# A change to a kernel

A Trainium2 kernel in raw Bass for eight cores. Each change is traced through the code before it is run; then its result is given, and at the end why.

## The inputs

From the reference program:

~~~python
D_MODEL = 1024
BATCH = 16
SEQ = 2048
DEPTH = 1
N_HEADS = 8
N_KV_HEADS = 2
HEAD_DIM = 64
Q_WIDTH = N_HEADS * HEAD_DIM
KV_WIDTH = N_KV_HEADS * HEAD_DIM
ROPE_THETA = 500000.0
ROT_FRACTION = 4
IDX_HEADS = 8
IDX_DIM = 64
IDXQ_WIDTH = IDX_HEADS * IDX_DIM
TOPK_MAX = 256
Q_BLOCK = 128
CONV_DIM = 512
CONV_WIDTH = 3
N_BRANCHES = 2
IN_SPLIT_SIZES = (Q_WIDTH, KV_WIDTH, KV_WIDTH, IDXQ_WIDTH, IDX_DIM, IDX_HEADS,
                  CONV_DIM, CONV_DIM, CONV_DIM, N_BRANCHES * D_MODEL)
IN_WIDTH = Q_WIDTH + 2 * KV_WIDTH + IDXQ_WIDTH + IDX_DIM + IDX_HEADS + 3 * CONV_DIM + N_BRANCHES * D_MODEL
N_GROUPS = 4
EXPERTS_PER_GROUP = 8
N_EXPERTS = N_GROUPS * EXPERTS_PER_GROUP
EXPERT_TOPK = 2
D_EXPERT = 512
EXPERT_BLOCK = 128
LN_EPS = 1e-5
DEEPNORM_ALPHA = (2 * DEPTH) ** 0.25
DEEPNORM_BETA = (8 * DEPTH) ** -0.25
def setup_inputs(seed: int = 0) -> dict:
    key = jax.random.key(seed)
    ks = jax.random.split(key, 20)
    nrm = jax.random.normal
    L = DEPTH
    v_lo = Q_WIDTH + KV_WIDTH
    v_hi = v_lo + KV_WIDTH
    w_in = nrm(ks[1], (L, D_MODEL, IN_WIDTH), jnp.float32) * D_MODEL ** -0.5
    w_in = w_in.at[:, :, v_lo:v_hi].multiply(DEEPNORM_BETA)
    return {
        "x": nrm(ks[0], (BATCH, SEQ, D_MODEL), jnp.float32),
        "w_in": w_in,
        "gate_bias": 0.01 * nrm(ks[2], (L, N_BRANCHES * D_MODEL), jnp.float32),
        "w_attn_up": nrm(ks[3], (L, Q_WIDTH, D_MODEL), jnp.float32) * Q_WIDTH ** -0.5 * DEEPNORM_BETA,
        "w_conv_up": nrm(ks[4], (L, CONV_DIM, D_MODEL), jnp.float32) * CONV_DIM ** -0.5 * DEEPNORM_BETA,
        "conv_w": nrm(ks[5], (L, CONV_WIDTH, CONV_DIM), jnp.float32) * CONV_WIDTH ** -0.5,
        "w_out": nrm(ks[6], (L, D_MODEL, D_MODEL), jnp.float32) * D_MODEL ** -0.5 * DEEPNORM_BETA,
        "ln1_g": 1.0 + 0.02 * nrm(ks[7], (L, D_MODEL), jnp.float32),
        "ln1_b": 0.02 * nrm(ks[8], (L, D_MODEL), jnp.float32),
        "router_group_w": nrm(ks[9], (L, D_MODEL, N_GROUPS), jnp.float32) * D_MODEL ** -0.5,
        "router_group_b": 0.01 * nrm(ks[10], (L, N_GROUPS), jnp.float32),
        "router_expert_w": nrm(ks[11], (L, N_GROUPS, D_MODEL, EXPERTS_PER_GROUP), jnp.float32) * D_MODEL ** -0.5,
        "router_expert_b": 0.01 * nrm(ks[12], (L, N_GROUPS, EXPERTS_PER_GROUP), jnp.float32),
        "w_gate_e": nrm(ks[13], (L, N_EXPERTS, D_MODEL, D_EXPERT), jnp.float32) * D_MODEL ** -0.5,
        "w_up_e": nrm(ks[14], (L, N_EXPERTS, D_MODEL, D_EXPERT), jnp.float32) * D_MODEL ** -0.5,
        "w_down_e": nrm(ks[15], (L, N_EXPERTS, D_EXPERT, D_MODEL), jnp.float32) * D_EXPERT ** -0.5 * DEEPNORM_BETA,
        "ln2_g": 1.0 + 0.02 * nrm(ks[16], (L, D_MODEL), jnp.float32),
        "ln2_b": 0.02 * nrm(ks[17], (L, D_MODEL), jnp.float32),
    }
~~~

## The kernel

This version passes the check below. Parts that the changes do not touch are left out, as marked.

~~~python
import numpy as np
import ml_dtypes
import concourse.bass as bass
import concourse.mybir as mybir
from contextlib import ExitStack
from concourse.bass_utils import run_bass_kernel_spmd
F32 = mybir.dt.float32
BF16 = mybir.dt.bfloat16
I32 = mybir.dt.int32
ALU = mybir.AluOpType
AF = mybir.ActivationFunctionType
AXX = mybir.AxisListType.X
# ... lines 13 to 18 left out
ALPHA = 2.0 ** 0.25
LN_EPS = 1e-5
# ... lines 21 to 27 stand in the diff
    at = [0] * len(parts)
    for _ in range(sum(n for _, n in parts)):
        k = min((k for k in range(len(parts)) if at[k] < parts[k][1]), key=lambda k: ((at[k] + 1) / parts[k][1], k))
        next(parts[k][0])
# ... lines 32 to 48 stand in the diff
        self.n = 0
    def up(self):
        self.n += 1
        return self.sem, 1
class Turn:
    def __init__(self):
        self.n = 0
    def take(self):
        self.n += 1
        return (self.n - 1) % 2
def index_steps(q):
    out = []
    for j in range(4 * (q % 4), 4 * (q % 4) + 4):
        length = 128 * (j + 1)
        for n in range((length + 511) // 512):
            for cp in range(4):
                out.append((j, n, cp, min(512, length - n * 512)))
    return out
def index_base(q):
    return sum(len(index_steps(k)) for k in range(q))
def tile_base(t):
    return index_base(t // 4) + sum(1 for s in index_steps(t // 4) if s[0] < t % NT)
# ... lines 71 to 82 stand in the diff
    return sum(rounds(k) - 1 for k in range(q))
def mask_groups(q):
    out = []
    for jq in range(4):
        j = 4 * (q % 4) + jq
        out += [(jq, g0, min(8, j + 1 - g0)) for g0 in range(0, j + 1, 8)]
    return out
# ... lines 90 to 98 stand in the diff
    EI = "ExternalInput"
    x_d = nc.dram_tensor("x", [2, S, D], F32, kind=EI)
# ... lines 101 to 118 left out
    xT_d = nc.dram_tensor("xT_scr", [8, 128, 8, 512], BF16, kind="Internal")
# ... lines 120 to 129 left out
    def sem(name):
        return nc.alloc_semaphore(name=name)
    whole = ExitStack()
    def sbuf(frame, name, shape, dtype):
        return frame.enter_context(nc.sbuf_tensor("s_" + name, list(shape), dtype))
    def psum(name, cols):
        return whole.enter_context(nc.psum_tensor("p_" + name, [128, cols], F32))
    P01, P23 = psum("P01", 1024), psum("P23", 1024)
    P4, P5, P6, P7 = psum("P4", 512), psum("P5", 512), psum("P6", 512), psum("P7", 512)
    PAB = (P01, P23)
    R = (P4[:, 0:512], P5[:, 0:512], P6[:, 0:512])
    YB = (P4[:, 0:512], P5[:, 0:512], P7[:, 0:512])
    Q = (P01[:, 0:512], P01[:, 512:1024], P23[:, 0:512], P23[:, 512:1024])
    consts = sbuf(whole, "consts", [128, 320], F32)
    ident_b = sbuf(whole, "ident_b", [128, 128], BF16)
# ... lines 145 to 152 left out
    fa = ExitStack()
    wtm = sbuf(fa, "wtm", [128, 8, 1352], BF16)
    cs_sb = sbuf(fa, "cs_sb", [128, 2, NT, 8], F32)
    xst = [sbuf(fa, f"xst{i}", [128, D], F32) for i in range(2)]
    xTt = [sbuf(fa, f"xTt{i}", [128, 8, 128], BF16) for i in range(2)]
    qq = [sbuf(fa, f"qq{i}", [128, 16, 64], BF16) for i in range(2)]
    rotq = [sbuf(fa, f"rotq{i}", [128, 16, 16], F32) for i in range(2)]
    kf = sbuf(fa, "kf", [128, 328], F32)
    kk1 = sbuf(fa, "kkone", [128, 3, 64], BF16)
    kk = [sbuf(fa, f"kk{i}", [128, 3, 2, 64], BF16) for i in range(2)]
    rt = [sbuf(fa, f"rt{i}", [128, 16, 8], F32) for i in range(4)]
    rk = [sbuf(fa, f"rk{i}", [128, 3, 8], F32) for i in range(4)]
    sc = [[sbuf(fa, f"sc{a}_{i}", [128, 128 * (9 + 4 * a + i)], F32) for i in range(4)] for a in range(2)]
# ... lines 166 to 175 stand in the diff
    rec = sbuf(fa, "rec", [128, 2, 4], F32)
    attn_tm = sbuf(fa, "attn_tm", [128, 4, 512], BF16)
    bst = [sbuf(fa, f"bst{i}", [128, 4, 4, 6], F32) for i in range(2)]
    mv = sbuf(fa, "mv", [128, 4, 2], F32)
    sd = sbuf(fa, "sd", [128, 4], F32)
    sa = sbuf(fa, "sa", [128, 2, 4], F32)
    am = sbuf(fa, "am", [128, 4], F32)
    wd = sbuf(fa, "wd", [128, 4], F32)
    lo4 = sbuf(fa, "lo4", [128, 4], F32)
    hs = sbuf(fa, "hs", [128, 16, 2, 4], F32)
    st8 = sbuf(fa, "st8", [128, 2, 4], F32)
    d8 = sbuf(fa, "d8", [128, 2, 4], F32)
    g4 = sbuf(fa, "g4", [128, 4], F32)
    cnt4 = sbuf(fa, "cnt4", [128, 4], F32)
    thr4 = sbuf(fa, "thr4", [128, 4], F32)
# ... lines 191 to 202 left out
    s_xTst = [sem(f"xT_stored{i}") for i in range(2)]
# ... lines 204 to 212 left out
    s_fta = sem("feat_a_copied")
# ... lines 214 to 220 stand in the diff
    s_thr = sem("count_targets_set")
# ... lines 222 to 230 left out
    s_mT = sem("mT_copied")
# ... lines 232 to 234 left out
    s_nrm = sem("attn_normalised")
    s_atr = sem("attn_transposed")
    s_aTc = sem("attnT_copied")
    s_aTst = sem("attnT_stored")
# ... lines 239 to 251 left out
    xTc = [sbuf(fb, f"xTc{i}", [128, 8, 512], BF16) for i in range(2)]
# ... lines 253 to 300 left out
    s_xTc = [sem(f"xT_loaded{i}") for i in range(2)]
# ... lines 302 to 382 left out
    PZ = ((P01[:, 0:512], P01[:, 512:1024]), (P23[:, 0:512], P23[:, 512:1024]), (P4[:, 0:512], P5[:, 0:512]), (P6[:, 0:512], P7[:, 0:512]))
# ... lines 384 to 398 stand in the diff
                u = take()
                P = PAB[u]
                if what == "X":
# ... lines 402 to 404 left out
                    for dc in range(8):
                        i = pe.transpose(P[:, dc * 128:(dc + 1) * 128], xst[t % 2][:, dc * 128:(dc + 1) * 128], ident_f)
                    i.then_inc(s_xtr, 1)
                    emptied[u] = [(s_xTa, t + 1), (s_xTd, t + 1)]
                elif what == "Q":
# ... lines 410 to 424 left out
                else:
# ... lines 426 to 431 left out
                    for c in range(8):
                        pe.transpose(bview(P)[:, c + 4 * (c // 4), :], q2[:, c * 128:(c + 1) * 128], ident_b[:])
                    for c in range(3):
                        i = pe.transpose(bview(P)[:, 12 + c, :], k2[:, c * 128:(c + 1) * 128], ident_b[:])
                    i.then_inc(s_tr2, 1)
                    emptied[u] = [(s_fta, t + 1), (s_ftd, t + 1)]
                yield
        def index(q):
            b = q // 4
            k0 = index_base(q)
            steps = index_steps(q)
            fi, fk = feat_i[q % 2], feat_k[b]
# ... lines 444 to 456 stand in the diff
                if k == 0:
                    pe.wait_ge(s_ftd, 4 * q + 4)
# ... lines 459 to 465 stand in the diff
            sum_heads(len(steps) - 1)
# ... lines 467 to 484 stand in the diff
            e0 = attn_base(q)
            n_s = 4 * c + 4
            fq, fk = feat_a[q % 4], feat_k[b]
            def weigh_values(hp, i):
                E = e0 + hp * n_s + i
# ... lines 490 to 495 stand in the diff
                            ins = pe.matmul(O[:, jj * 65:(jj + 1) * 65], lhsT=ebuf[E % 3][:, hh, jj * 128:(jj + 1) * 128],
                                            rhs=V_aug[b][:, i, hp // 2, :], start=(i == 0 and jj == 0),
                                            stop=(i == 4 * c + jj), skip_group_check=True)
                ins.then_inc(s_pv, 1)
            for hp in range(4):
                kvh = hp // 2
                for i in range(n_s):
                    off = max(0, i - 4 * c) * 128
                    u = take()
                    P = PAB[u]
                    if hp == 0 and i == 0:
                        pe.wait_ge(s_mT, mask_base(q + 1))
# ... lines 508 to 510 left out
                    pe.matmul(P[:, off:512], lhsT=fk[0:64, kvh, i * 128:(i + 1) * 128], rhs=fq[0:64, hp, off:512], start=True, stop=False)
                    pe.matmul(P[:, 512 + off:1024], lhsT=fk[64:128, kvh, i * 128:(i + 1) * 128], rhs=fq[64:128, hp, off:512], start=True, stop=False)
                    pe.matmul(P[:, off:512], lhsT=ident_b[:], rhs=mT[c % 2][:, i, off:512], start=False, stop=True)
                    pe.matmul(P[:, 512 + off:1024], lhsT=ident_b[:], rhs=mT[c % 2][:, i, off:512], start=False, stop=True).then_inc(s_s, 1)
                    emptied[u] = [(s_exp, e0 + hp * n_s + i + 1)]
                    if i > 0:
# ... lines 517 to 531 stand in the diff
                if k == 0:
                    pe.wait_ge(s_xTc[g % 2], 16 * (g // 2 + 1))
                    if g == 0:
                        pe.wait_ge(s_wfm, 48)
                        pe.wait_ge(s_exp, N_ATT)
                        pe.wait_ge(s_nrm, 32)
                        pe.wait_ge(s_aTc, 16)
                for r, col0 in ((0, k * 128), (1, 1024 + k * 128), (2, 512 + k * 128)):
# ... lines 540 to 544 left out
                    for dc in range(8):
                        ins = pe.matmul(Q[u % 4], lhsT=wfm[:, dc, col0:col0 + 128], rhs=xTc[g % 2][:, dc, :], start=(dc == 0), stop=(dc == 7))
# ... lines 547 to 679 left out
        def combine(ti):
# ... lines 681 to 692 left out
            for hf in range(2):
                pe.matmul(PZ[ti % 4][hf], lhsT=dgm[ti % 4][:, 0, :], rhs=Y0[ti % NBF][:, hf * 512:(hf + 1) * 512], start=False, stop=False)
# ... lines 695 to 701 stand in the diff
            for k in range(12):
# ... lines 703 to 713 left out
        for ex in range(NEXP):
# ... lines 715 to 723 left out
    def act_program(act):
        turn = Turn()
        def project(q):
            for what, tt in PROJECT:
                t = 4 * q + tt
                P = PAB[turn.take()]
                if what == "X":
                    act.wait_ge(s_xtr, t + 1)
                    if t >= 2:
                        act.wait_ge(s_projk, t - 1)
                        act.wait_ge(s_xTst[t % 2], 16 * (t // 2))
                    act.activation(out=xTt[t % 2][:, 0:4, :], in_=P[:, 0:512].rearrange("p (c t) -> p c t", t=128), func=AF.Copy).then_inc(s_xTa, 1)
                elif what == "Q":
                    v16 = P[:].rearrange("p (h d) -> p h d", d=64)
                    act.wait_ge(s_projq, t + 1)
                    if t >= 2:
                        act.wait_ge(s_tr2, t - 1)
                        act.wait_ge(s_ropeq, t - 1)
                    act.activation(out=rotq[t % 2][:], in_=v16[:, :, 0:16], func=AF.Copy)
                    act.activation(out=qq[t % 2][:, :, 16:64], in_=v16[:, :, 16:64], func=AF.Copy).then_inc(s_qcp, 1)
                elif what == "K":
                    act.wait_ge(s_projk, t + 1)
                    if t >= 1:
                        act.wait_ge(s_vwi, t)
                        act.wait_ge(s_kdup, t)
                    act.activation(out=kf[:], in_=P[:, 0:328], func=AF.Copy).then_inc(s_kcp, 1)
                else:
                    act.wait_ge(s_tr2, t + 1)
                    if tt == 0 and q >= 4:
                        act.wait_ge(s_aTst, 16 * (q - 3))
                    act.activation(out=feat_a[q % 4][:, :, tt * 128:(tt + 1) * 128], in_=bview(P)[:, 0:4, :], func=AF.Copy).then_inc(s_fta, 1)
                yield
        def index(q):
            k0 = index_base(q)
            steps = index_steps(q)
            def score_copy(k):
                j, n, cp, N = steps[k]
                if cp == 3:
# ... lines 762 to 770 stand in the diff
            score_copy(len(steps) - 1)
            yield
            yield
        def search(q):
            by_act = searched(q)[1]
            act.wait_ge(s_mom, q + 1)
            act.activation(out=sd[:], in_=mv[:, :, 1], func=AF.Sqrt).then_inc(s_sig, 1)
# ... lines 778 to 786 stand in the diff
                            act.wait_ge(s_st_ini, q + 1)
                            if q > 0:
                                act.wait_ge(s_mtr, mask_base(q))
                        else:
                            act.wait_ge(s_st, move_base(q) + it)
                        act.activation(out=mk[jq][:, 0:L], in_=sc[q % 2][jq][:, 0:L], func=AF.Sign, bias=st8[:, 1, jq:jq + 1], scale=1.0,
# ... lines 793 to 798 stand in the diff
                act.wait_ge(s_mtr, m + 1)
                if m == 0:
# ... lines 801 to 807 stand in the diff
        def attn(q):
            c = q % 4
            e0 = attn_base(q)
            n_s = 4 * c + 4
            for hp in range(4):
                for i in range(n_s):
                    P = PAB[turn.take()]
                    E = e0 + hp * n_s + i
                    off = max(0, i - 4 * c) * 128
                    act.wait_ge(s_s, E + 1)
                    if E >= 3:
                        act.wait_ge(s_pv, E - 2)
# ... lines 820 to 830 stand in the diff
                n = 4 * g + k
# ... lines 832 to 834 left out
                act.activation(out=cin2[k % 2][:], in_=Q[(3 * k) % 4], func=AF.Copy).then_inc(s_cin, 1)
# ... lines 836 to 843 left out
            act.activation(out=gA2[dmc % 2][:], in_=Q[0], func=AF.Sigmoid, bias=gb[:, dmc:dmc + 1], scale=1.0).then_inc(s_gA, 1)
# ... lines 845 to 847 left out
            act.activation(out=gC2[dmc % 2][:], in_=Q[1], func=AF.Sigmoid, bias=gb[:, 8 + dmc:9 + dmc], scale=1.0).then_inc(s_gC, 1)
        def back(g, k):
# ... lines 850 to 852 left out
            if 6 <= k < 10:
# ... lines 854 to 858 left out
                act.activation(out=hbf[4 * (g % 2) + jj][:], in_=ys[jj][:], func=AF.Copy).then_inc(s_hbf, 1)
                for hf in range(2):
# ... lines 861 to 864 left out
                    act.activation(out=hT[:, 4 * hf:4 * hf + 4, :], in_=R[v % 3].rearrange("p (c t) -> p c t", t=128), func=AF.Copy).then_inc(s_hT, 1)
# ... lines 866 to 871 left out
        def slots_copy(ex, st):
# ... lines 873 to 876 left out
            act.activation(out=xsT[ex % 2][:, :, st * 128:(st + 1) * 128], in_=bview(P6), func=AF.Copy).then_inc(s_xsT[0], 1)
        def gate(ex, fc):
# ... lines 879 to 882 left out
            act.activation(out=sg[fc % 2][:], in_=PAB[n % 2][:, 0:CAP], func=AF.Silu).then_inc(s_sg, 1)
        def y_copy(ex):
            for st in range(3):
                n = 3 * ex + st
                act.wait_ge(s_dn, 2 * n + 1)
                if n >= 3:
# ... lines 889 to 895 stand in the diff
            for k in range(12):
# ... lines 897 to 906 left out
        for ex in range(NEXP):
# ... lines 908 to 919 left out
    def dve_program(dve):
        step = Count(s_dv)
        turn = Turn()
        def project(q):
            for what, tt in PROJECT:
                t = 4 * q + tt
                P = PAB[turn.take()]
                if what == "X":
                    dve.wait_ge(s_xtr, t + 1)
                    if t >= 2:
                        dve.wait_ge(s_projk, t - 1)
                        dve.wait_ge(s_xTst[t % 2], 16 * (t // 2))
                    dve.tensor_copy(out=xTt[t % 2][:, 4:8, :], in_=P[:, 512:1024].rearrange("p (c t) -> p c t", t=128)).then_inc(s_xTd, 1)
                elif what == "T":
                    dve.wait_ge(s_tr2, t + 1)
                    if tt == 0 and q >= 2:
                        dve.wait_ge(s_qk, index_base(q - 1))
                    tok = slice(tt * 128, (tt + 1) * 128)
                    key = slice((t % NT) * 128, (t % NT + 1) * 128)
                    dve.tensor_copy(out=feat_i[q % 2][:, :, tok], in_=bview(P)[:, 8:12, :])
                    dve.tensor_copy(out=feat_k[q // 4][:, :, key], in_=bview(P)[:, 12:15, :]).then_inc(s_ftd, 1)
                yield
        def index(q):
            k0 = index_base(q)
            steps = index_steps(q)
            def moments(k):
                j, n, cp, N = steps[k]
                w = min(512, 128 * j - 512 * n)
                if cp == 3 and j >= 2 and w > 0:
                    dve.wait_ge(s_sc, (k0 + k) // 4 + 1)
                    dve.bn_stats(out=bst[q % 2][:, j % 4, n, :], in_=sc[q % 2][j % 4][:, n * 512:n * 512 + w]).then_inc(*step.up())
# ... lines 951 to 961 stand in the diff
            moments(len(steps) - 2)
            yield
            moments(len(steps) - 1)
            yield
        def search(q):
            c = q % 4
            by_dve, by_act = searched(q)
            n_it = rounds(q)
            def compare(it):
                dve.wait_ge(s_dv, step.n)
                dve.wait_ge(s_cnt, sign_base(q) + (it + 1) * len(by_act))
# ... lines 973 to 1008 left out
            yield
# ... lines 1010 to 1018 stand in the diff
                            dve.wait_ge(s_st_ini, q + 1)
                            if q > 0:
                                dve.wait_ge(s_mtr, mask_base(q))
                        else:
                            dve.wait_ge(s_st, move_base(q) + it)
                        dve.tensor_scalar(out=mk[jq][:, 0:L], in0=sc[q % 2][jq][:, 0:L], scalar1=st8[:, 0, jq:jq + 1], scalar2=None,
                                          op0=ALU.is_ge, op1=ALU.add, accum_out=cnt4[:, jq:jq + 1]).then_inc(*step.up())
# ... lines 1026 to 1029 left out
            dve.tensor_tensor(out=lo4[:], in0=st8[:, 0, :], in1=d8[:, 0, :], op=ALU.add).then_inc(*step.up())
            if c == 0:
# ... lines 1032 to 1037 stand in the diff
                    L = 128 * (4 * c + jq + 1)
                    if c == 0 and jq < 2:
                        dve.wait_ge(s_msk, 4 * q + jq + 1)
                        if q > 0:
                            dve.wait_ge(s_mtr, mask_base(q))
                    dve.tensor_scalar(out=mk[jq][:, 0:L], in0=sc[q % 2][jq][:, 0:L], scalar1=lo4[:, jq:jq + 1], scalar2=None,
# ... lines 1044 to 1046 left out
        def attn(q):
            n_s = 4 * (q % 4) + 4
            for hp in range(4):
                for i in range(n_s):
                    turn.take()
                    yield
                dve.wait_ge(s_pv, attn_base(q) + (hp + 1) * n_s)
                if hp == 0 and q >= 1:
                    dve.wait_ge(s_atr, 2 * q)
                if 4 * q + hp > 0:
                    dve.wait_ge(s_nrm, 4 * q + hp)
                for hh, O in ((0, P4), (1, P7)):
                    O3 = O[:, 0:260].rearrange("p (j d) -> p j d", d=65)
                    dve.reciprocal(out=rec[:, hh, :], in_=O3[:, :, 64]).then_inc(*step.up())
                dve.wait_ge(s_dv, step.n)
                for hh, O in ((0, P4), (1, P7)):
                    hd = 2 * hp + hh
                    O3 = O[:, 0:260].rearrange("p (j d) -> p j d", d=65)
                    ins = dve.tensor_tensor(out=attn_tm[:, :, hd * 64:(hd + 1) * 64], in0=O3[:, :, 0:64],
# ... lines 1066 to 1073 stand in the diff
                ycv = ycv2[k % 2]
                dve.wait_ge(s_cv, 12 * g + 3 * k + 2)
# ... lines 1076 to 1080 left out
                dve.tensor_tensor(out=u1[:, k, 2:514], in0=Q[(3 * k + 1) % 4], in1=cin2[k % 2][:], op=ALU.mult).then_inc(s_u, 1)
# ... lines 1082 to 1093 left out
                dve.tensor_tensor(out=convT[:, k, :], in0=Q[(3 * k + 2) % 4], in1=ycv[:], op=ALU.mult).then_inc(s_cT, 1)
# ... lines 1095 to 1101 left out
            dve.tensor_tensor(out=m12[dmc % 2][:], in0=Q[2], in1=gA2[dmc % 2][:], op=ALU.mult).then_inc(s_m1, 1)
            dve.wait_ge(s_ub, n + 1)
            dve.wait_ge(s_gC, n + 1)
            dve.tensor_tensor(out=m22[dmc % 2][:], in0=Q[3], in1=gC2[dmc % 2][:], op=ALU.mult).then_inc(s_m2, 1)
# ... lines 1106 to 1190 left out
        def ranked(g):
# ... lines 1192 to 1197 left out
            dve.tensor_tensor(out=base[:], in0=P7[:, 384:416], in1=base[:], op=ALU.add).then_inc(*step.up())
# ... lines 1199 to 1206 left out
        def slots_copy(ex):
# ... lines 1208 to 1211 left out
            dve.tensor_copy(out=xsT[ex % 2][:, :, 128:256], in_=bview(P6)).then_inc(s_xsT[1], 1)
        def hidden(ex, fc):
# ... lines 1214 to 1217 left out
            dve.tensor_tensor(out=hidT[ex % 2][:, fc, :], in0=PAB[n % 2][:, 512:512 + CAP], in1=sg[fc % 2][:], op=ALU.mult).then_inc(s_hid, 1)
# ... lines 1219 to 1252 left out
        dve.tensor_copy(out=ident_b[:], in_=ident_f).then_inc(s_ini_dve, 1)
        dve.memset(ones_b[:], 1.0)
        dve.tensor_copy(out=tri_b[:], in_=tri).then_inc(s_ini_dve, 1)
# ... lines 1256 to 1263 stand in the diff
            front(0, k)
# ... lines 1265 to 1275 left out
        for ex in range(NEXP):
# ... lines 1277 to 1289 left out
    def pool_program(pool):
# ... lines 1291 to 1294 left out
        def zero(zi):
            pool.dma_start(out=xs_d[zi * 128:(zi + 1) * 128, :], in_=zeros_d.ap()).then_inc(s_zero, 16)
# ... lines 1297 to 1306 left out
        def project(q):
            b = q // 4
            for what, tt in PROJECT:
                t = 4 * q + tt
                tb = t % NT
                if what == "K":
                    cosq, sinq = (cs_sb[:, a, tb, :].unsqueeze(1).to_broadcast([128, 16, 8]) for a in range(2))
                    cosk, sink = (cs_sb[:, a, tb, :].unsqueeze(1).to_broadcast([128, 3, 8]) for a in range(2))
                    k3 = kf[:, 0:192].rearrange("p (h d) -> p h d", d=64)
                    pool.wait_ge(s_qcp, t + 1)
                    if t == 0:
                        pool.wait_ge(s_cs, 32)
                    if t >= 1:
                        pool.wait_ge(s_ropeq, t)
                        pool.wait_ge(s_kdup, t)
                    rotate(rotq[t % 2][:], cosq, sinq, rt, qq[t % 2], s_ropeq)
                    pool.wait_ge(s_kcp, t + 1)
                    rotate(k3, cosk, sink, rk, kk1, s_pl)
                    step.n += 1
                    pool.tensor_copy(out=kk1[:, :, 16:64], in_=k3[:, :, 16:64]).then_inc(*step.up())
                    if t == 0:
                        pool.wait_ge(s_ini_pool, 1)
                    pool.tensor_copy(out=V_aug[b][:, tb, :, 0:64], in_=kf[:, 192:320].rearrange("p (h d) -> p h d", d=64))
                    pool.tensor_copy(out=wi_sb[b][:, tb, :], in_=kf[:, 320:328]).then_inc(s_vwi, 1)
                    pool.wait_ge(s_pl, step.n)
                    if t >= 2:
                        pool.wait_ge(s_tr2, t - 1)
                    pool.tensor_copy(out=kk[t % 2][:], in_=kk1[:].unsqueeze(2).to_broadcast([128, 3, 2, 64])).then_inc(s_kdup, 1)
                yield
        def index(q):
            b = q // 4
            k0 = index_base(q)
            steps = index_steps(q)
            def mask_future(k):
                j, n, cp, N = steps[k]
                if cp == 3 and (n + 1) * 512 >= 128 * (j + 1):
                    pool.wait_ge(s_sc, (k0 + k) // 4 + 1)
# ... lines 1344 to 1347 left out
            for k, (j, n, cp, N) in enumerate(steps):
                if j != last:
                    t = NT * b + j
                    pool.wait_ge(s_vwi, t + 1)
                    if t >= 2:
                        pool.wait_ge(s_mmd, tile_base(t - 1))
# ... lines 1354 to 1363 left out
            mask_future(len(steps) - 1)
            yield
        def search(q):
            by_dve = searched(q)[0]
            if q > 0:
                pool.wait_ge(s_mk, 4 * q - 3)
            for jq in range(4):
                L = 128 * (4 * (q % 4) + jq + 1)
                ins = pool.memset(thr4[:, jq:jq + 1], TOPK - 0.5 if jq in by_dve else 2.0 * TOPK - 1.0 - L)
            ins.then_inc(s_thr, 1)
            yield
            pool.wait_ge(s_h0, q + 1)
            for it in range(1, rounds(q)):
                ins = pool.tensor_scalar(out=hs[:, it, :, :], in0=hs[:, 0, :, :], scalar1=0.5 ** it, scalar2=0.0, op0=ALU.mult, op1=ALU.add)
            ins.then_inc(s_hs, 1)
# ... lines 1379 to 1391 stand in the diff
                    pool.wait_ge(s_cT, 4 * g)
# ... lines 1393 to 1429 left out
        for s in range(-2, 9):
# ... lines 1431 to 1447 stand in the diff
            for k in range(12):
# ... lines 1449 to 1468 left out
    def sp_program(sp):
# ... lines 1470 to 1473 left out
        def xT_store(t):
            sp.wait_ge(s_xTa, t + 1)
            sp.wait_ge(s_xTd, t + 1)
            sp.dma_start(out=xT_d[t // 4, :, :, (t % 4) * 128:(t % 4 + 1) * 128], in_=xTt[t % 2][:]).then_inc(s_xTst[t % 2], 16)
        def attn_store(q):
            sp.wait_ge(s_aTc, 2 * q + 2)
            sp.dma_start(out=attnT_d[:, :, q * 512:(q + 1) * 512], in_=feat_a[q % 4][:]).then_inc(s_aTst, 16)
# ... lines 1481 to 1486 left out
        def front(g, k):
            if k == 0:
# ... lines 1489 to 1496 stand in the diff
                    sp.dma_start(out=xTc[(g + 1) % 2][:], in_=xT_d[g + 1]).then_inc(s_xTc[(g + 1) % 2], 16)
# ... lines 1498 to 1528 left out
        sp.dma_start(out=consts[:], in_=const_d.ap()).then_inc(s_const, 16)
# ... lines 1530 to 1540 left out
                attn_store(s - 1)
        sp.wait_ge(s_mk, 32)
# ... lines 1543 to 1550 stand in the diff
        sp.dma_start(out=wout[:], in_=woutc_d.ap().rearrange("(c p) n -> p c n", p=128)).then_inc(s_wout, 16)
        sp.dma_start(out=ln1g[:], in_=lnp_d[0:1, :].partition_broadcast(128)).then_inc(s_bsm, 16)
        sp.dma_start(out=ln1b[:], in_=lnp_d[1:2, :].partition_broadcast(128)).then_inc(s_bsm, 16)
        sp.dma_start(out=wr[:], in_=wr_d.ap().rearrange("(c p) n -> p c n", p=128)).then_inc(s_bsm, 16)
# ... lines 1555 to 1562 stand in the diff
            if g == 7:
# ... lines 1564 to 1577 left out
        for ex in range(NEXP):
# ... lines 1579 to 1584 left out
        sp.dma_start(out=ln2g[:], in_=lnp_d[2:3, :].partition_broadcast(128)).then_inc(s_bsm, 16)
        sp.dma_start(out=ln2b[:], in_=lnp_d[3:4, :].partition_broadcast(128)).then_inc(s_bsm, 16)
# ... lines 1587 to 1605 left out
def _rope_tables():
    half = 8
# ... lines 1608 to 1648 left out
~~~

## The check

Each version is built for the chip and then run in the instruction-level simulator with its race detector on. The run must end, and the outputs must be finite and agree with the reference within bounds. A version can fail by a data race, a semaphore race, a deadlock, NaN or inf, wrong values, a read of memory that it has not written, or a refusal by the build. The simulator fills memory that was never written with NaN and refuses most reads of bytes that still belong to an earlier tile.

## Change 1, to the kernel above

~~~diff
--- before.py
+++ after.py
@@ -21,7 +21,7 @@
 TOPK = 256
 NEG = -1.0e30
 NBF = 8
-CASTS = (0, 1, 1, 2, 2, 2, 2, 2, 3, 3, 2)
+CASTS = (0, 0, 1, 1, 1, 2, 2, 2, 2, 2, 1)
 def bview(t, n=128):
     return t[:].bitcast(BF16).rearrange("p (c t) -> p c t", t=n)
 def weave(parts):
@@ -32,17 +32,21 @@
         at[k] += 1
     for part, _ in parts:
         assert next(part, "end") == "end"
-def stage(s, attn, index, search, project):
-    parts = []
+def stage(s, attn, index, search, mask, project):
+    first, output, second = [], [], []
     if 0 <= s - 1 < 8:
-        parts.append((attn(s - 1), attn_len(s - 1)))
+        first.append((attn(s - 1), attn_len(s - 1)))
+        output.append((mask(s - 1, True), 2))
+    if 0 <= s < 8:
+        first.append((search(s), search_len(s)))
+        second.append((mask(s, False), len(mask_groups(s)) + 1))
     if 0 <= s + 1 < 8:
-        parts.append((index(s + 1), len(index_steps(s + 1)) + 2))
-    if 0 <= s < 8:
-        parts.append((search(s), search_len(s)))
+        second.append((index(s + 1), len(index_steps(s + 1)) + 2))
     if 0 <= s + 2 < 8:
-        parts.append((project(s + 2), len(PROJECT)))
-    weave(parts)
+        second.append((project(s + 2), len(PROJECT)))
+    weave(first)
+    weave(output)
+    weave(second)
 class Count:
     def __init__(self, sem):
         self.sem = sem
@@ -71,12 +75,11 @@
 def attn_base(q):
     return sum(4 * (4 * (k % 4) + 4) for k in range(q))
 def attn_len(q):
-    return 4 * (4 * (q % 4) + 5) + 2
+    return 4 * (4 * (q % 4) + 5)
 def rounds(q):
     return 16 if q % 4 == 0 else 13
 def searched(q):
-    cols = [jq for jq in range(4) if 4 * (q % 4) + jq >= 2]
-    return cols[:len(cols) // 2], cols[len(cols) // 2:]
+    return ([2, 3], []) if q % 4 == 0 else ([0, 1], [2, 3]) if q % 4 == 1 else ([0, 1, 2], [3])
 def sign_base(q):
     return sum(rounds(k) * len(searched(k)[1]) for k in range(q))
 def move_base(q):
@@ -90,9 +93,9 @@
 def mask_base(q):
     return sum(len(mask_groups(k)) for k in range(q))
 def search_len(q):
-    return 2 + 2 * rounds(q) + 1 + len(mask_groups(q)) + 1
-PROJECT = (("X", 0), ("Q", 0), ("K", 0), ("X", 1), ("T", 0), ("Q", 1), ("K", 1), ("X", 2), ("T", 1), ("Q", 2), ("K", 2),
-           ("X", 3), ("T", 2), ("Q", 3), ("K", 3), ("T", 3))
+    return 2 + 3 * rounds(q) + 1
+PROJECT = (("X", 0), ("X", 1), ("Q", 0), ("K", 0), ("Q", 1), ("K", 1), ("X", 2), ("T", 0), ("Q", 2), ("K", 2), ("X", 3), ("T", 1),
+           ("Q", 3), ("K", 3), ("T", 2), ("T", 3))
 N_ATT = attn_base(8)
 def build_program():
     nc = bass.Bass("TRN2", target_bir_lowering=False, dynamic_dma_scratch_size=4096)
@@ -166,10 +169,10 @@
     feat_i = [sbuf(fa, f"feat_i{i}", [128, 4, 512], BF16) for i in range(2)]
     dg = [sbuf(fa, f"dg{i}", [128, 8, 128], BF16) for i in range(2)]
     rbuf = [sbuf(fa, f"rbuf{i}", [128, 2, 512], BF16) for i in range(3)]
-    feat_a = [sbuf(fa, f"feat_a{i}", [128, 4, 512], BF16) for i in range(4)]
     feat_k = [sbuf(fa, f"feat_k{i}", [128, 3, S], BF16) for i in range(2)]
     V_aug = [sbuf(fa, f"V_aug{i}", [128, NT, 2, 65], BF16) for i in range(2)]
     wi_sb = [sbuf(fa, f"wi_sb{i}", [128, NT, 8], F32) for i in range(2)]
+    feat_a = [sbuf(fa, f"feat_a{i}", [128, 4, 512], BF16) for i in range(4)]
     mk = [sbuf(fa, f"mk{i}", [128, 128 * (13 + i)], BF16) for i in range(4)]
     mT = [sbuf(fa, f"mT{i}", [128, 12 + 4 * i, 512], BF16) for i in range(2)]
     ebuf = [sbuf(fa, f"ebuf{i}", [128, 2, 512], BF16) for i in range(3)]
@@ -214,7 +217,8 @@
     s_ftd = sem("feat_i_and_k_copied")
     s_dg = sem("head_weights_on_diagonal")
     s_qk = sem("index_products")
-    s_relu = sem("relu_done")
+    s_relu_a = sem("relu_by_act")
+    s_relu_d = sem("relu_by_dve")
     s_mmd = sem("heads_summed")
     s_sc = sem("scores_copied")
     s_msk = sem("scores_masked")
@@ -384,15 +388,11 @@
     def pe_program(pe):
         turn = Turn()
         emptied = [[], []]
-        free_t = []
         def take():
             u = turn.take()
             for signal, n in emptied[u]:
                 pe.wait_ge(signal, n)
             return u
-        def take_t():
-            for signal, n in free_t:
-                pe.wait_ge(signal, n)
         def project(q):
             for what, tt in PROJECT:
                 t = 4 * q + tt
@@ -444,13 +444,20 @@
             def sum_heads(k):
                 j, n, cp, N = steps[k]
                 K = k0 + k
-                pe.wait_ge(s_relu, K + 1)
+                acc = (P5, P7)[K // 4 % 2]
+                if K % 2 == 0:
+                    pe.wait_ge(s_relu_a, K // 2 + 1)
+                else:
+                    pe.wait_ge(s_relu_d, K // 2 + 1)
                 if cp == 0:
                     pe.wait_ge(s_dg, NT * b + j + 1)
-                    if K >= 4:
-                        pe.wait_ge(s_sc, K // 4)
-                pe.matmul(P5[:, 0:N], lhsT=dg[j % 2][:, 2 * cp, :], rhs=rbuf[K % 3][:, 0, 0:N], start=(cp == 0), stop=False)
-                pe.matmul(P5[:, 0:N], lhsT=dg[j % 2][:, 2 * cp + 1, :], rhs=rbuf[K % 3][:, 1, 0:N], start=False, stop=(cp == 3)).then_inc(s_mmd, 1)
+                    if K >= 8:
+                        pe.wait_ge(s_sc, K // 4 - 1)
+                if k < 8 and cp == 0 and q >= 2:
+                    pe.wait_ge(s_nrm, 4 * q - 4)
+                    pe.wait_ge(s_aTc, 2 * q - 2)
+                pe.matmul(acc[:, 0:N], lhsT=dg[j % 2][:, 2 * cp, :], rhs=rbuf[K % 3][:, 0, 0:N], start=(cp == 0), stop=False)
+                pe.matmul(acc[:, 0:N], lhsT=dg[j % 2][:, 2 * cp + 1, :], rhs=rbuf[K % 3][:, 1, 0:N], start=False, stop=(cp == 3)).then_inc(s_mmd, 1)
             for k, (j, n, cp, N) in enumerate(steps):
                 u = take()
                 P = PAB[u]
@@ -459,7 +466,7 @@
                 tok = slice((j % 4) * 128, (j % 4 + 1) * 128)
                 pe.matmul(P[:, 0:N], lhsT=fi[0:64, cp, tok], rhs=fk[0:64, 2, n * 512:n * 512 + N], start=True, stop=True)
                 pe.matmul(P[:, 512:512 + N], lhsT=fi[64:128, cp, tok], rhs=fk[64:128, 2, n * 512:n * 512 + N], start=True, stop=True).then_inc(s_qk, 1)
-                emptied[u] = [(s_relu, k0 + k + 1)]
+                emptied[u] = [((s_relu_a, s_relu_d)[(k0 + k) % 2], (k0 + k) // 2 + 1)]
                 if k > 0:
                     sum_heads(k - 1)
                 yield
@@ -467,18 +474,31 @@
             yield
             yield
         def search(q):
-            for _ in range(2 + 2 * rounds(q) + 1):
-                yield
+            for _ in range(search_len(q)):
+                yield
+        def mask(q, output):
+            if output:
+                pe.wait_ge(s_nrm, 4 * q + 4)
+                pe.wait_ge(s_mT, mask_base(q + 1))
+                for half, pt in ((0, P6), (1, P5)):
+                    for jj in range(2):
+                        for hc in range(4):
+                            ins = pe.transpose(bview(pt)[:, 4 * jj + hc, :], attn_tm[:, 2 * half + jj, hc * 128:(hc + 1) * 128], ident_b[:])
+                    ins.then_inc(s_atr, 1)
+                    yield
+                return
             m = mask_base(q)
             yield
+            if q >= 1:
+                pe.wait_ge(s_aTc, 2 * q)
             for jq, g0, ng in mask_groups(q):
                 pe.wait_ge(s_mk, 4 * q + jq + 1)
-                take_t()
+                if m >= 2:
+                    pe.wait_ge(s_mT, m - 1)
                 for i in range(ng):
-                    ins = pe.transpose(bview(P6)[:, i, :], mk[jq][:, (g0 + i) * 128:(g0 + i + 1) * 128], ident_b[:])
+                    ins = pe.transpose(bview((P6, P4)[m % 2])[:, i, :], mk[jq][:, (g0 + i) * 128:(g0 + i + 1) * 128], ident_b[:])
                 m += 1
                 ins.then_inc(s_mtr, 1)
-                free_t[:] = [(s_mT, m)]
                 yield
         def attn(q):
             b, c = q // 4, q % 4
@@ -490,6 +510,8 @@
                 pe.wait_ge(s_exp, E + 1)
                 if i == 0 and 4 * q + hp > 0:
                     pe.wait_ge(s_nrm, 4 * q + hp)
+                if i == 0 and hp == 0:
+                    pe.wait_ge(s_sc, index_base(min(q + 2, 8)) // 4)
                 for hh, O in ((0, P4), (1, P7)):
                     for jj in range(4):
                         if i <= 4 * c + jj:
@@ -517,15 +539,6 @@
                         weigh_values(hp, i - 1)
                     yield
                 weigh_values(hp, n_s - 1)
-                yield
-            pe.wait_ge(s_nrm, 4 * q + 4)
-            for half in range(2):
-                take_t()
-                for jj in range(2):
-                    for hc in range(4):
-                        ins = pe.transpose(bview(P6)[:, 4 * jj + hc, :], attn_tm[:, 2 * half + jj, hc * 128:(hc + 1) * 128], ident_b[:])
-                ins.then_inc(s_atr, 1)
-                free_t[:] = [(s_aTc, 2 * q + half + 1)]
                 yield
         def front(g, k):
             if k < 4:
@@ -695,7 +708,7 @@
                 ins = pe.matmul(PZ[ti % 4][hf], lhsT=dgm[ti % 4][:, 1, :], rhs=Y1[ti % NBF][:, hf * 512:(hf + 1) * 512], start=False, stop=True)
             ins.then_inc(s_zs, 1)
         for s in range(-2, 9):
-            stage(s, attn, index, search, project)
+            stage(s, attn, index, search, mask, project)
         for k in range(12):
             front(0, k)
         for g in range(8):
@@ -762,9 +775,17 @@
                     act.wait_ge(s_mmd, k0 + k + 1)
                     if k == 3 and q >= 2:
                         act.wait_ge(s_mk, 4 * q - 4)
-                    act.activation(out=sc[q % 2][j % 4][:, n * 512:n * 512 + N], in_=P5[:, 0:N], func=AF.Copy).then_inc(s_sc, 1)
-            for k in range(len(steps)):
-                turn.take()
+                    acc = (P5, P7)[(k0 + k) // 4 % 2]
+                    act.activation(out=sc[q % 2][j % 4][:, n * 512:n * 512 + N], in_=acc[:, 0:N], func=AF.Copy).then_inc(s_sc, 1)
+            for k, (j, n, cp, N) in enumerate(steps):
+                K = k0 + k
+                P = PAB[turn.take()]
+                if K % 2 == 0:
+                    act.wait_ge(s_qk, K + 1)
+                    if K >= 3:
+                        act.wait_ge(s_mmd, K - 2)
+                    act.activation(out=rbuf[K % 3][:, :, 0:N], in_=P[:].rearrange("p (a n) -> p a n", a=2)[:, :, 0:N],
+                                   func=AF.Relu).then_inc(s_relu_a, 1)
                 if k > 0:
                     score_copy(k - 1)
                 yield
@@ -778,9 +799,9 @@
             yield
             yield
             for it in range(rounds(q)):
-                for half in range(2):
-                    if half < len(by_act):
-                        jq = by_act[half]
+                for turn_i in range(3):
+                    if turn_i < len(by_act):
+                        jq = by_act[turn_i]
                         L = 128 * (4 * (q % 4) + jq + 1)
                         if it == 0:
                             act.wait_ge(s_msk, 4 * q + jq + 1)
@@ -793,6 +814,14 @@
                                        accum_out=cnt4[:, jq:jq + 1]).then_inc(s_cnt, 1)
                     yield
             yield
+        def mask(q, output):
+            if output:
+                for half, pt in ((0, P6), (1, P5)):
+                    act.wait_ge(s_atr, 2 * q + half + 1)
+                    act.activation(out=feat_a[q % 4][:, :, half * 256:(half + 1) * 256].rearrange("p h (j t) -> p h j t", t=128),
+                                   in_=bview(pt)[:, 0:8, :].rearrange("p (j h) t -> p h j t", h=4), func=AF.Copy).then_inc(s_aTc, 1)
+                    yield
+                return
             m = mask_base(q)
             yield
             for jq, g0, ng in mask_groups(q):
@@ -801,7 +830,7 @@
                     act.wait_ge(s_ini_pool, 1)
                 if m == mask_base(q) and q >= 2:
                     act.wait_ge(s_s, attn_base(q - 1))
-                act.activation(out=mT[q % 2][:, g0:g0 + ng, jq * 128:(jq + 1) * 128], in_=bview(P6)[:, 0:ng, :],
+                act.activation(out=mT[q % 2][:, g0:g0 + ng, jq * 128:(jq + 1) * 128], in_=bview((P6, P4)[m % 2])[:, 0:ng, :],
                                func=AF.Identity, bias=negb[:, 0:1], scale=30000.0).then_inc(s_mT, 1)
                 m += 1
                 yield
@@ -820,11 +849,6 @@
                     act.activation(out=ebuf[E % 3][:, :, off:512], in_=P[:].rearrange("p (a n) -> p a n", a=2)[:, :, off:512],
                                    func=AF.Exp, scale=0.125).then_inc(s_exp, 1)
                     yield
-                yield
-            for half in range(2):
-                act.wait_ge(s_atr, 2 * q + half + 1)
-                act.activation(out=feat_a[q % 4][:, :, half * 256:(half + 1) * 256].rearrange("p h (j t) -> p h j t", t=128),
-                               in_=bview(P6)[:, 0:8, :].rearrange("p (j h) t -> p h j t", h=4), func=AF.Copy).then_inc(s_aTc, 1)
                 yield
         def front(g, k):
             if k < 4:
@@ -889,7 +913,7 @@
                     act.wait_ge(s_yst[n % 3], 16 * (n // 3))
                 act.activation(out=ysb[n % 3][:, 0:512], in_=YB[2 * n % 3], func=AF.Copy).then_inc(s_ylo, 1)
         for s in range(-2, 9):
-            stage(s, attn, index, search, project)
+            stage(s, attn, index, search, mask, project)
         for k in range(12):
             front(0, k)
         for g in range(8):
@@ -951,11 +975,12 @@
             for k, (j, n, cp, N) in enumerate(steps):
                 K = k0 + k
                 P = PAB[turn.take()]
-                dve.wait_ge(s_qk, K + 1)
-                if K >= 3:
-                    dve.wait_ge(s_mmd, K - 2)
-                dve.tensor_scalar(out=rbuf[K % 3][:, :, 0:N], in0=P[:].rearrange("p (a n) -> p a n", a=2)[:, :, 0:N],
-                                  scalar1=0.0, scalar2=None, op0=ALU.max).then_inc(s_relu, 1)
+                if K % 2 == 1:
+                    dve.wait_ge(s_qk, K + 1)
+                    if K >= 3:
+                        dve.wait_ge(s_mmd, K - 2)
+                    dve.tensor_scalar(out=rbuf[K % 3][:, :, 0:N], in0=P[:].rearrange("p (a n) -> p a n", a=2)[:, :, 0:N],
+                                      scalar1=0.0, scalar2=None, op0=ALU.max).then_inc(s_relu_d, 1)
                 if k >= 2:
                     moments(k - 2)
                 yield
@@ -1010,9 +1035,9 @@
             for it in range(n_it):
                 if it > 0:
                     move(it - 1)
-                for half in range(2):
-                    if half < len(by_dve):
-                        jq = by_dve[half]
+                for turn_i in range(3):
+                    if turn_i < len(by_dve):
+                        jq = by_dve[turn_i]
                         L = 128 * (4 * c + jq + 1)
                         if it == 0:
                             dve.wait_ge(s_msk, 4 * q + jq + 1)
@@ -1032,6 +1057,12 @@
                 dve.wait_ge(s_dv, step.n)
                 dve.memset(lo4[:, 0:2], -1.0e29).then_inc(*step.up())
             yield
+        def mask(q, output):
+            if output:
+                yield
+                yield
+                return
+            c = q % 4
             dve.wait_ge(s_dv, step.n)
             for jq, g0, ng in mask_groups(q):
                 if g0 == 0:
@@ -1066,8 +1097,6 @@
                                             in1=rec[:, hh, :].unsqueeze(2).to_broadcast([128, 4, 64]), op=ALU.mult)
                 ins.then_inc(s_nrm, 1)
                 yield
-            yield
-            yield
         def front(g, k):
             if k < 4:
                 n = 4 * g + k
@@ -1256,8 +1285,8 @@
         dve.memset(mv[:], 0.0)
         dve.memset(cnt4[:], 0.0).then_inc(s_ini_dve, 1)
         for s in range(-2, 9):
-            stage(s, attn, index, search, project)
-        dve.wait_ge(s_aTst, 16 * 8)
+            stage(s, attn, index, search, mask, project)
+        dve.wait_ge(s_aTc, 16)
         dve.memset(epsb[:], LN_EPS).then_inc(s_ini_dve, 1)
         dve.memset(base[:], 0.0).then_inc(s_ini_dve, 1)
         for k in range(12):
@@ -1379,13 +1408,16 @@
             yield
             for _ in range(search_len(q) - 2):
                 yield
+        def mask(q, output):
+            for _ in range(2 if output else len(mask_groups(q)) + 1):
+                yield
         def attn(q):
             for _ in range(attn_len(q)):
                 yield
         def front(g, k):
             c = g % 4
             if k == 0 and g < 6:
-                for ex in range(20 + 2 * g, 22 + 2 * g):
+                for ex in range(14 + 3 * g, 17 + 3 * g):
                     cast(ex)
             if k == 0 and c == 0:
                 if g > 0:
@@ -1431,17 +1463,17 @@
             first = sum(CASTS[:s + 2])
             for ex in range(first, first + CASTS[s + 2]):
                 cast(ex)
-            if -1 <= s < 7:
-                for zi in range(12 * s + 12, 12 * s + 24):
+            if 0 <= s < 8:
+                for zi in range(12 * s, 12 * s + 12):
                     zero(zi)
-            if s == 0:
+            if s == 1:
                 for r0 in range(0, D, 256):
                     pool.dma_start(out=wfmc_d[r0:r0 + 256, :], in_=wfm_d[r0:r0 + 256, :]).then_inc(s_wcast, 16)
-            if s == 1:
+            if s == 2:
                 for source, target in ((waup_d, waupc_d), (wcup_d, wcupc_d), (wout_d, woutc_d)):
                     pool.dma_start(out=target.ap(), in_=source.ap()).then_inc(s_wcast, 16)
-            stage(s, attn, index, search, project)
-        pool.wait_ge(s_aTst, 16 * 8)
+            stage(s, attn, index, search, mask, project)
+        pool.wait_ge(s_aTc, 16)
         for k in range(12):
             front(0, k)
         for g in range(8):
@@ -1489,8 +1521,6 @@
                 if g > 0:
                     sp.wait_ge(s_ua, 8 * g)
                 sp.dma_start(out=aTc[:], in_=attnT_d[:, :, g * 512:(g + 1) * 512]).then_inc(s_aT, 16)
-                if g == 0:
-                    sp.dma_start(out=xTc[0][:], in_=xT_d[0]).then_inc(s_xTc[0], 16)
                 if g + 1 < 8:
                     if g > 0:
                         sp.wait_ge(s_gc, 8 * g)
@@ -1543,8 +1573,10 @@
         sp.wait_ge(s_wcast, 16 * 7)
         for dst, src, signal in ((gb[:], gb_d.ap(), s_bsm), (cw[:], convw_d.ap(), s_bsm)):
             sp.dma_start(out=dst, in_=src).then_inc(signal, 16)
-        for c0 in (0, 1536, 2560):
-            c1 = {0: 1536, 1536: 2560, 2560: 3584}[c0]
+        sp.wait_ge(s_xTst[0], 16 * 16)
+        sp.wait_ge(s_xTst[1], 16 * 16)
+        sp.dma_start(out=xTc[0][:], in_=xT_d[0]).then_inc(s_xTc[0], 16)
+        for c0, c1 in ((0, 1536), (1536, 2560), (2560, 3584)):
             sp.dma_start(out=wfm[:, :, c0:c1], in_=wfmc_d[:, c0:c1].rearrange("(c p) n -> p c n", p=128)).then_inc(s_wfm, 16)
         sp.dma_start(out=waup[:], in_=waupc_d.ap().rearrange("(c p) n -> p c n", p=128)).then_inc(s_waup, 16)
         sp.dma_start(out=wcup[:], in_=wcupc_d.ap().rearrange("(c p) n -> p c n", p=128)).then_inc(s_wcup, 16)
@@ -1555,8 +1587,6 @@
         sp.dma_start(out=rb[:], in_=rb_d[0:1, :].partition_broadcast(128)).then_inc(s_bsm, 16)
         attn_store(7)
         sp.wait_ge(s_aTst, 16 * 8)
-        for i in range(2):
-            sp.wait_ge(s_xTst[i], 16 * 16)
         for k in range(12):
             front(0, k)
         for g in range(8):
~~~

### Trace

1. Hunks in order.
- CASTS: new counts per stage.
- `stage`: three weaves per stage (attn+search, output mask, then mask+index+project).
- `attn_len`, `searched`, `search_len`, PROJECT: new lengths and order.
- feat_a moves behind wi_sb.
- s_relu splits into s_relu_a and s_relu_d.
- PE: `free_t` goes; sums alternate P5/P7; mask transposes alternate P6/P4; output transposes use P6/P5.
- ACT: takes even relus, and gains `mask`.
- DVE: keeps odd relus, gains `mask`, and waits s_aTc 16 instead of s_aTst 128.
- Pool: casts, zeros and weight casts move by stage; same wait change.
- SP: the xTc[0] load moves before attn_store(7), and the s_xTst waits move ahead of it.

2. Do the generators yield what `weave` asserts? Attn: each hp gives n_s+1 yields, so 4(4c+5), on PE, ACT and DVE; pool uses `attn_len`. Search on ACT: 2+3r+1. On DVE the old total less groups+1 leaves two yields before the loop, then 3r and one. Pool yields 2 plus `search_len(q) - 2`. Mask: PE and ACT yield once, then per group; output gives two everywhere. DVE mask's closing lines are left out, but the old total needed groups+1 there. The counts agree.

3. Do the PAB turns stay aligned? Only project, index and attn call `take`, once per step, on PE, ACT and DVE; all run the same weave. Neither mask nor search takes.

4. Relu split. Each tile contributes a multiple of four steps, so k0 is a multiple of 4. K=0: ACT, s_relu_a 1. K=1: DVE, s_relu_d 1. K=5: DVE, value 3 = 5//2+1. `emptied[u]` names the same parity and value. For rbuf[K%3], the writer waits s_mmd K-2, meaning the sum of K-3 finished. At K=3 (DVE) the slot was ACT's K=0; s_mmd 1 orders both the read and, through PE's relu wait, the older write.

5. Accumulator banks. Group G=K//4 uses P5 for even G and P7 for odd. For K>=8, the wait `s_sc, K // 4 - 1` requires G-1 copies, which includes G-2, the last user. G=2 waits 1; G=3 waits 2. ACT chooses the same bank by `(k0 + k) // 4 % 2`.

6. P5/P7 against other users. index(q) runs in stage q-1, after attn(q-2) and its output. At k=0 and k=4 PE waits s_nrm 4q-4 and s_aTc 2q-2, which are exactly the ends of attn(q-2) and its second transpose copy. Both banks are guarded. For q=1 no attention has run. In reverse, attn(q) opens P7 after `s_sc >= index_base(min(q + 2, 8)) // 4`, covering index(q+1), the latest index issued. Its P4 use follows s_mT mask_base(q+1).

7. Does losing `take_t` leave P6 or P4 exposed? Output(q) waits s_mT mask_base(q+1), so earlier P6 reads ended; its P5 use follows attn's s_sc wait. Mask(q) waits s_aTc 2q, covering P6 from output(q-1). P4's normalising reads ended at output's s_nrm 4q+4, earlier on PE. For groups, m>=2 waits s_mT m-1, which retires m-2 in the same bank; m=2 waits 1. ACT uses the same m%2. Each transpose set is at most 8×128 bf16, 2 KiB, one bank. A collision would be an error rather than a stall, by the Trainium skill's PSUM page, but these waits separate the engines.

8. SBUF around mask and output. attn_tm is rewritten after s_atr 2q; mT[q%2] after s_s attn_base(q-1), past attn(q-2). mk[jq] rewrites wait s_mtr mask_base(q) in round 0 or in the c==0 branch. ACT's Sign writes to mk precede DVE's final write through s_cnt. With c==0 `by_act` is empty, so compare waits sign_base(q)+0, already met; thr4 follows `jq in by_dve`. `sc` for q+1 waits s_mk 4q before overwriting q-1's scores.

9. New PROJECT order: X0 X1 Q0 K0 Q1 K1 X2 T0 Q2 K2 X3 T1 Q3 K3 T2 T3. Q2 needs s_tr2 through T0, which precedes it; Q3 needs T1, also earlier. K2 and K3 on pool need the same. X2 needs K0, X3 needs K1; the next quarter's X1 needs K3. No wait points forward. T0 for q>=4 needs s_aTst 16(q-3), the store of q-4, whose output ran a stage before. SP's loop body is left out.

10. Can the stage deadlock? The sign round at `it` needs move it-1, which DVE issues at the same slot from s_cnt of earlier slots. PE's mask group sits one yield after DVE's write. sum_heads(k-1) needs relus from earlier slots; ACT's relu K needs sum K-3. Every wait points backward or to the producer in the same slot.

11. Counts of bulk copies. CASTS sums to 14; six groups of three give 14..31. Zeros run 0..95 as before. wcast still totals 4+3=7, matching `16 * 7`.

12. SP early load. xT_d[0] and all stores are complete at s_xTst 256 on both halves (16 stores each), so the DRAM read is ordered. The load follows s_mk 32, after project(7), index(7) and all sc reads. fa bytes before feat_k sum to 46752+51200+8192+4096+6144 = 116384, all dead then. Only feat_k onwards is live in attn(7). xTc's address in fb is left out, so no overlap can be shown.

13. Is feat_a read by attn_store(7) while front buffers are written? s_xTc[0] formerly implied s_aTst 128; it no longer does. feat_a now lies at 150304..166688 rather than 116384..132768 in fa. Early writers are cin2, u1, ycv, convT, gA2, gC2, epsb, base; the aTc load and xTc[1] still follow s_aTst. The addresses of those small tensors are left out. feat_k, V_aug, mT and ebuf below or above are retired by s_aTc 16, since ACT's last copy follows PE, which waited s_nrm 32. This is a residual uncertainty, not a shown fault.

14. Weighing: every printed PSUM and slot reuse has a matching wait. The riskiest access is the reuse of P5/P7 by index after output and attention, closed by `pe.wait_ge(s_aTc, 2 * q - 2)` with the s_nrm wait. The unprinted fb layout leaves a race against attn_store(7) possible. The forecast is a pass.

Verdict before the run: it passes the check (chance of passing: 79 in 100).

### Result

The version passed the check.

## Why change 1 passed

A near version deadlocked:

~~~text
DeadlockException: Deadlock detected!
simulate(): machine quiescent with 5 timeline(s) still parked — deadlock:
  Core 0: PE waits for ACT, ACT waits for PE.
  Core 0: PE is stuck at I-1218 (EventSemaphore, just before kernel.py:458): attnT_copied (Sem147) is 0 and must be >= 2. ACT I-17661 (Activation, kernel.py:820) would add 1, but comes 77 instructions after I-17584, where ACT is stuck; 15 more instructions would add to it.
[cut]
~~~

From that version to this one:

~~~diff
--- before.py
+++ after.py
@@ -34,8 +34,8 @@
         assert next(part, "end") == "end"
 def stage(s, attn, index, search, mask, project):
-    first, second = [], []
+    first, output, second = [], [], []
     if 0 <= s - 1 < 8:
         first.append((attn(s - 1), attn_len(s - 1)))
-        second.append((mask(s - 1, True), 2))
+        output.append((mask(s - 1, True), 2))
     if 0 <= s < 8:
         first.append((search(s), search_len(s)))
@@ -46,4 +46,5 @@
         second.append((project(s + 2), len(PROJECT)))
     weave(first)
+    weave(output)
     weave(second)
 class Count:
~~~

In stage 1, `index(2)` sums its first score groups in P5 and P7. The output transposes of `attn(0)` also use P5. PE therefore runs `pe.wait_ge(s_aTc, 2 * q - 2)`, which is 2 at q=2, before it opens a group. ACT reaches 2 only after PE has issued both transpose sets in `mask(0, True)`. That wait can end only if PE issues those transposes first.

`weave(output)` between `weave(first)` and `weave(second)` ensures this on every engine. Code decides this: PE issues its program in order, so it cannot pass a wait whose producer stands behind it.

The near version put the output in `second`, with 2 steps. `index(2)` has 48 steps plus 2. Its first sum falls in its second visit, at key 2/50 = 0.04. The first output step has key 1/2 = 0.5. The message agrees: PE is stuck on `attnT_copied` at 0, needing 2, and 16 ACT increments are still to come (one plus "15 more"). The stuck wait is the one in `sum_heads`: before that point the near file lacks only the line `weave(output)`, so its line 458 is line 459 of this version, which by the hunk at +444 is the first `pe.matmul` of `sum_heads`, directly after `pe.wait_ge(s_aTc, 2 * q - 2)`. `mask(1, False)` asks for the same 2 through `pe.wait_ge(s_aTc, 2 * q)`, but comes later in that weave. The printed part of the message does not name the wait that holds ACT.

The trace in hindsight. The forecast was right. Step 6 decided it: index comes "after attn(q-2) and its output", with the s_nrm and s_aTc waits. Step 10 passed the deadlock question in general terms and did not name the s_aTc wait that caught the near version. Step 7 is false in "P4's normalising reads ended at output's s_nrm 4q+4, earlier on PE": ahead of `mask(q, False)` stands `mask(q - 1, True)`, which waits 4q. The other numbers recount correctly, among them 116384 and 150304. Steps 2, 8, 9, 12 and 13, among others, leaned on left-out lines. The pass settles, for the simulator, the doubt of step 13 about early front writes against `attn_store(7)`; on a chip this is not run.

To carry over. When a wait guards a PSUM bank that two interleaved generators share on one in-order engine, check that the weave issues the producer of the awaited count before the wait on that engine, as well as that the wait exists.
